# A change to a kernel

A Trainium2 kernel in raw Bass. Each change is traced through the code before it is run; then its result is given, and at the end why.

## The inputs

From the reference program:

~~~python
D_MODEL = 1024
BATCH = 1
SEQ = 512
DEPTH = 1
CHUNK = 64
Q_BLOCK = 128
N_MEM = 256
MIX_WIDTH = D_MODEL
FOX_WIDTH = MIX_WIDTH // 2
HGRN_WIDTH = MIX_WIDTH - FOX_WIDTH
FOX_HEAD_DIM = 64
FOX_HEADS = FOX_WIDTH // FOX_HEAD_DIM
HGRN_KEY_DIM = 128
HGRN_HEADS = HGRN_WIDTH // HGRN_KEY_DIM
HGRN_VAL_DIM = HGRN_WIDTH // HGRN_HEADS
X_HEADS = 4
X_HEAD_DIM = D_MODEL // X_HEADS
D_FF = 4 * D_MODEL
EPS = 1e-6
SPLITS = (FOX_WIDTH, FOX_WIDTH, FOX_WIDTH, FOX_HEADS, HGRN_WIDTH, HGRN_WIDTH, HGRN_WIDTH, HGRN_WIDTH)
IN_COLS = sum(SPLITS)
DEPTH_2 = 2
GRID_W = 64
POOL_WINDOWS = (2, 4, 8, 16)
N_POOL_GROUPS = 4
POOL_GROUP_DIM = D_MODEL // 8
POOL_DIM = N_POOL_GROUPS * POOL_GROUP_DIM
ATT_HEADS = 8
ATT_KV_HEADS = 2
ATT_HEAD_DIM = D_MODEL // 16
ATT_Q_DIM = ATT_HEADS * ATT_HEAD_DIM
ATT_KV_DIM = ATT_KV_HEADS * ATT_HEAD_DIM
ROPE_THETA = 10000.0
EVEN_IN_DIM = POOL_DIM + ATT_Q_DIM + 2 * ATT_KV_DIM
EVEN_MIX_DIM = POOL_DIM + ATT_Q_DIM
MLSTM_HEADS = 8
CONV_K = 5
def setup_inputs(seed=0):
    out = dict(first_inputs(seed))
    for name, value in second_inputs(seed + 1).items():
        if name != "x":
            out[name + "_2"] = value
    return out
def setup_inputs(seed=0):
    import zlib
    import numpy as np
    out = dict(_drawn_inputs(seed))
    spreads = {}
    factors = {'norm_mix_g': 3.332,
     'hgrn_lb_logits': 8.0,
     'hgrn_norm_g': 6.187,
     'norm_x_g': 8.0,
     'norm_mem_g': 8.0,
     'norm_ff_g': 2.985,
     'ev_b_pool_2': 6.106,
     'ev_q_gain_2': 8.0,
     'ev_k_gain_2': 8.0,
     'od_conv_b_2': 25.502}
    for name, (base, spread) in spreads.items():
        noise = np.random.default_rng([zlib.crc32(name.encode()), seed]).standard_normal(out[name].shape)
        drawn = base * np.exp(spread * noise) if base else spread * noise
        out[name] = __import__('jax').numpy.asarray(drawn.astype(out[name].dtype))
    for name, factor in factors.items():
        out[name] = (out[name] * factor).astype(out[name].dtype)
    return out
~~~

## The kernel

This version passes the check below. Parts that the changes do not touch are left out, as marked.

~~~python
from contextlib import ExitStack
import numpy as np
import concourse.bass as bass
from concourse import mybir
F32 = mybir.dt.float32
F32R = mybir.dt.float32r
BF16 = mybir.dt.bfloat16
U32 = mybir.dt.uint32
ALU = mybir.AluOpType
ACT = mybir.ActivationFunctionType
AX = mybir.AxisListType.X
P = 128
D = 1024
S = 512
KC = D // P
TB = S // P
M_MEM = 256
EPS = 1e-6
UC = 256
FF1 = 4096
FF2 = 2816
FOX_H, FOX_D = 8, 64
HG_H = 4
# ... lines 24 to 35 left out
def plan():
    units = []
    def add(w, k0, kc, c0, cols, blocks=2):
        units.append((w, k0, kc, c0, cols, blocks))
# ... lines 40 to 42 left out
    stage("in")
    for c0 in (0, 256, 512, 768):
        add("w_in", 0, KC, c0, UC)
    add("w_in", 0, KC, 1536, P, 1)
# ... lines 47 to 54 stand in the diff
    stage("xq")
    for c0 in range(0, D, UC):
        add("w_xq", 0, KC, c0, UC)
    stage("xo")
    for c0 in range(0, D, UC):
        add("w_xo", 0, KC, c0, UC)
    stage("ff1")
    for g in range(FF1 // D):
        for c0 in range(g * D, (g + 1) * D, UC):
            add("w1", 0, KC, c0, UC)
        for c0 in range(0, D, UC):
            add("w2", g * KC, KC, c0, UC)
    stage("ev_in")
    for c0 in (1024, 512, 768, 0, 256):
        add("ev_w_in_2", 0, KC, c0, UC)
    stage("ev_out")
    for c0 in range(0, D, UC):
        add("ev_w_out_2", 0, KC, c0, UC)
    for layer in range(2):
# ... lines 74 to 84 left out
        for g0 in range(0, FF2, D):
# ... lines 86 to 88 left out
            for c0 in range(0, D, UC):
                add(f"ffn_w2_2.{layer}", g0 // P, min(g0 + D, FF2) // P - g0 // P, c0, UC)
    stage("end")
    return units, at
UNITS, AT = plan()
N_UNITS = len(UNITS)
BLOCK0 = [sum(u[5] for u in UNITS[:n]) for n in range(N_UNITS + 1)]
BY_ACT = [u[0].startswith("ffn_w1") for u in UNITS for _ in range(u[5])]
TAKEN = [sum(not x for x in BY_ACT[:b]) for b in range(len(BY_ACT) + 1)]
# ... lines 98 to 110 stand in the diff
                      ("ff1_u", 32), ("ev_norm", 8), ("ev_mix", 8), ("ff2_0_norm", 8), ("ff2_0_u", 22),
                      ("od_norm", 8), ("od_mix", 8), ("ff2_1_norm", 8), ("ff2_1_u", 22)):
    Q0[_name] = _q
    _q += _count
ATT = {
    "fox": dict(heads=FOX_H, step0=0, pv0=0, pvh=1, q0=Q0["mix"], col0=0),
# ... lines 117 to 140 left out
def add(i, count):
    return count if i is None else i + count
# ... lines 143 to 149 left out
def bass_block_pair(nc, a, out):
    BASE = 16512
    top = [0]
    def place(name, shape, dt, offset=None):
        size = int(np.prod(shape[1:])) * (2 if dt == BF16 else 4)
        if offset is None:
            offset = top[0]
            top[0] += -(-size // 32) * 32
        return nc.alloc_sbuf_tensor_at(name, shape, dt, offset=BASE + offset), offset
    raw = [place(f"raw{i}", [P, KC, UC], F32)[0] for i in range(2)]
    wH = [place(f"wH{i}", [P, KC, UC], F32R)[0] for i in range(2)]
    wL = [place(f"wL{i}", [P, KC, UC], F32R)[0] for i in range(2)]
    xT = place("xT", [P, KC, S], F32)[0]
    hnH, HN = place("hnH", [P, KC, S], F32R)
    hnL = place("hnL", [P, KC, S], F32R)[0]
    uH, UHOFF = place("uH", [P, KC, S], F32R)
    uL, ULOFF = place("uL", [P, KC, S], F32R)
# ... lines 167 to 174 left out
    T, TOFF = [], []
# ... lines 176 to 191 left out
    AR = top[0]
    assert BASE + AR + 57600 <= 229344, AR
    ident = cst[:, C_IDENT, :]
    ones = cst[:, C_ONES, :]
    eps = small[:, 0:1]
# ... lines 197 to 205 left out
    mstat = small[:, 56:64]
    mden = small[:, 64:72]
    hstat = small[:, 72:104]
    hrs = small[:, 104:136]
# ... lines 210 to 227 left out
    gg = place("gg", [P, HG_H, S], F32, AR + 49152)[0]
    pr = [place(f"pr{i}", [P, S], F32, HN + (26624 if i == 3 else 2048 * i))[0] for i in range(PR_RING)]
    pT = [place(f"pT{i}", [P, TB, S], F32, HN + 6144 + 8192 * i)[0] for i in range(2)]
    fpr = R + [ssum, gsum]
    fpT = [place(f"fpT{i}", [P, S], F32, ULOFF + 8192 + 2048 * i)[0] for i in range(4)]
    fbc = T
    frows = nc.dram_tensor("frows", [FOX_H, S], F32, kind="Internal").ap()
    fz = place("fz", [FOX_H, S], F32, TOFF[0])[0]
    frow = [place(f"frow{i}", [FOX_H, S], F32, o)[0] for i, o in enumerate((SQOFF[0], SQOFF[1], TOFF[1]))]
# ... lines 237 to 243 stand in the diff
    kd = place("kd", [P, S], F32, HN + 18432)[0]
    eb = place("eb", [P, S], F32, HN + 20480)[0]
    ed = place("ed", [P, S], F32, HN + 22528)[0]
    kdT = place("kdT", [P, 3, P], F32, HN + 24576)[0]
    st = place("st", [P, 3, P], F32, HN + 26112)[0]
# ... lines 249 to 259 stand in the diff
    adacc = [place(f"adacc{i}", [P, UC], F32, AR + 8192 * ADA_RING + 1024 * i)[0] for i in range(2)]
    pu = place("pu", [P, 4, S + 24], F32, AR)[0]
    evq = place("evq", [P, 5, S], F32, AR + 8704)[0]
    evv = place("evv", [P, TB, P], F32, AR + 18944)[0]
    evf = R[0]
    kdup = place("kdup", [P, 2, S], F32, AR + 20992)[0]
    cosb = place("cosb", [P, S], F32, AR + 25088)[0]
    sinb = place("sinb", [P, S], F32, AR + 27136)[0]
    icnt = place("icnt", [P, 4, S], F32, AR + 29184)[0]
# ... lines 269 to 302 left out
    with ExitStack() as ctx:
        ps = [ctx.enter_context(nc.psum_tensor(f"ps{i}", [P, S], F32)) for i in range(8)]
# ... lines 305 to 308 left out
        blk_done = sem("blk_done")
        blk_taken = sem("blk_taken")
        op_t, op_hi, op_lo = sem("op_t"), sem("op_hi"), sem("op_lo")
# ... lines 312 to 317 left out
        astep = sem("astep")
        gstep = sem("gstep")
        sc_done, mx_done, ex_done, pn_done, tp_done, pt_done, pv_done = (
            sem("sc_done"), sem("mx_done"), sem("ex_done"), sem("pn_done"), sem("tp_done"), sem("pt_done"), sem("pv_done"))
# ... lines 322 to 325 left out
        h_d, h_e, h_q, h_k, h_pl, h_at = sem("h_d"), sem("h_e"), sem("h_q"), sem("h_k"), sem("h_pl"), sem("h_at")
        h_eb, h_qb, h_kd, h_kt, h_kts, h_sp, h_st, h_o, h_os = (
            sem("h_eb"), sem("h_qb"), sem("h_kd"), sem("h_kt"), sem("h_kts"), sem("h_sp"), sem("h_st"), sem("h_o"), sem("h_os"))
        h_sq, h_sum, h_rs, h_t, h_inv, h_bc = sem("h_sq"), sem("h_sum"), sem("h_rs"), sem("h_t"), sem("h_inv"), sem("h_bc")
        mem_in, m_root, m_n, m_tr, m_t = sem("mem_in"), sem("m_root"), sem("m_n"), sem("m_tr"), sem("m_t")
# ... lines 331 to 356 left out
        def _(sp):
            def load(n, value=None, src=None):
                w, k0, kc, c0, c, _ = UNITS[n]
                if n >= 2:
                    sp.wait_ge(w_lo, halves((n if value is None else value) - 1))
                if src is None:
                    src = weight_view(w)[:, k0:k0 + kc, c0:c0 + c]
                sp.dma_start(raw[n % 2][:, 0:kc, 0:c], src).then_inc(raw_in[n % 2], 16)
            def loads(first, last):
                for n in range(first, last):
                    load(n)
# ... lines 368 to 380 left out
            for name, r0 in (("ev_q_gain_2", V_QG), ("ev_k_gain_2", V_KG)):
                for half in range(2):
                    sp.dma_start(vrow[r0:r0 + 1, half * 64:half * 64 + 64], a[name][0:1, :]).then_inc(vec_in, 16)
# ... lines 384 to 386 left out
            def gates_everywhere(h):
                if h >= 2:
                    sp.wait_ge(mx_done, TB * (h - 1))
                sp.dma_start(fbc[h % 2][:], frows[h:h + 1, :].to_broadcast([P, S])).then_inc(f_bc[h % 2], 16)
            loads(0, FOX_UNIT + 2)
# ... lines 392 to 396 left out
            for h in range(2, FOX_H):
                load(FOX_UNIT + h)
                gates_everywhere(h)
# ... lines 400 to 409 stand in the diff
                adav = a["ada_w_2"][layer].rearrange("(k p) n -> p k n", p=P)
                sp.dma_start(adaw[m % ADA_RING][:], adav[:, :, bass.ds(i * (group * UC) + m * UC, UC)]).then_inc(
                    ada_in[m % ADA_RING], 16)
            n0 = AT["ff1"][0]
            w1v, w2v = weight_view("w1"), weight_view("w2")
            sp.wait_ge(op_lo, Q0["x_att"] + 8)
# ... lines 416 to 443 left out
            sp.wait_ge(op_lo, Q0["ev_mix"] + 8)
            gated_ffn(0)
            loads(AT["od_in"][0], AT["od_in"][0] + 2)
            sp.wait_ge(op_lo, Q0["od_norm"] + 8)
            sp.dma_start(hgain[:], a["od_head_gain_2"].rearrange("o h v -> o (h v)").to_broadcast([P, D])).then_inc(gain_in, 16)
# ... lines 449 to 469 left out
        def _(pool):
            def low(n, value=None):
                _, _, kc, _, c, _ = UNITS[n]
                pool.wait_ge(w_hi, (n if value is None else value) + 1)
                for k0, k1 in ((0, kc // 2), (kc // 2, kc)):
                    nc.gpsimd.tensor_tensor(wL[n % 2][:, k0:k1, 0:c], raw[n % 2][:, k0:k1, 0:c],
                                            wH[n % 2][:, k0:k1, 0:c].bitcast(F32), ALU.subtract).then_inc(w_lo, 1)
            def lows(first, last):
                for n in range(first, last):
                    low(n)
            def second_low(name, n, value=None):
                pool.wait_ge(inv_done, NORMS[name] + 1)
                low(n, value)
            lows(0, AT["out"][0] + 1)
            v = 0
            for h in range(HG_H):
                for l, L in enumerate(HG_LEVELS):
                    pool.wait_ge(h_e, v + 1)
# ... lines 488 to 499 stand in the diff
                    if u == 1:
                        second_low("ff1", n0 + u, i * 8 + (n0 + u))
                    else:
                        low(n0 + u, i * 8 + (n0 + u))
            n = AT["ev_in"][0]
            low(n)
            pool.wait_ge(e_inv, 1)
            lows(n + 1, AT["ev_out"][0] + 1)
            pool.wait_ge(ev_in, 64)
            g = 0
            for grp, w in enumerate(WINDOWS):
                pool.wait_ge(blk_taken, TAKEN[BLOCK0[AT["ev_in"][0]] + 7 + grp])
                src, half = pu[:, grp, :], 1
                for lev in range(grp + 1):
# ... lines 514 to 517 left out
                    nc.gpsimd.tensor_tensor(dst[:, 0:n_out], src[:, 0:n_out], src[:, half:half + n_out], ALU.add).then_inc(gstep, 1)
                    g += 1
                    src, half = dst[:], 2 * half
# ... lines 521 to 569 left out
        def _(act):
            acts = [0]
            def chain(ins):
                acts[0] += 1
                ins.then_inc(astep, 1)
                act.wait_ge(astep, acts[0])
            def high(n, i=None, du=0, db=0):
                if n >= N_UNITS:
                    return
                _, _, kc, _, c, _ = UNITS[n]
                act.wait_ge(raw_in[n % 2], add(None if i is None else i * (8 * du), 16 * (n // 2 + 1)))
                if n >= 2:
                    act.wait_ge(blk_done, add(None if i is None else i * db, BLOCK0[n - 1]))
                nc.scalar.activation(wH[n % 2][:, 0:kc, 0:c], raw[n % 2][:, 0:kc, 0:c], ACT.Copy).then_inc(w_hi, 1)
            def squares(name, b, js, gain=None):
                for j in js:
                    act.wait_ge(blk_taken, TAKEN[b + j + 1])
                    for g in range(1 if gain is None else 2):
                        q = SQ0[name] + (j if gain is None else 2 * j + g)
                        if q >= 2:
                            act.wait_ge(sq_added, q - 1)
                        scale = gain(j) if g else 1.0
                        nc.scalar.activation(sq[q % 2][:], xT[:, j, :], ACT.Square, scale=scale).then_inc(sq_done, 1)
# ... lines 593 to 599 left out
            def roots(name):
                act.wait_ge(sum_done, NORMS[name])
                act.wait_ge(inv_done, NORMS[name])
                nc.scalar.activation(root, ps[6][:, 0:4], ACT.Sqrt, bias=eps, scale=1.0 / D).then_inc(root_done, 1)
            def high_op(q, dstH, src, wait, bias=None):
                act.wait_ge(*wait)
                if bias is None:
                    nc.scalar.activation(dstH, src, ACT.Copy).then_inc(op_hi, 1)
                else:
                    nc.scalar.activation(dstH, src, ACT.Identity, bias=bias).then_inc(op_hi, 1)
# ... lines 610 to 618 left out
            def attention(kind):
# ... lines 620 to 622 left out
                for s in range(ns + 7):
                    g = c["step0"] + s
                    if s < ns:
                        i = s % TB
                        act.wait_ge(mx_done, g + 1)
                        act.wait_ge(tp_done, g - PR_RING + 1)
                        m = g % PR_RING
                        nc.scalar.activation(pr[m][:, 0:width], ps[4 + g % 2][:, 0:width], ACT.Exp, bias=nmax[:, m:m + 1],
                                             accum_out=rsum[:, m:m + 1]).then_inc(ex_done, 1)
# ... lines 632 to 641 left out
                    for o in outputs(kind, s - 5):
                        act.wait_ge(pv_done, c["pv0"] + (o + 1 if kind == "cross" else 2 * o + 2))
                        nc.scalar.activation(uH[:, c["col0"] + o, :], ps[o % 2][:], ACT.Copy).then_inc(op_hi, 1)
            def fox_attention():
                ns = FOX_H * TB
                for s in range(ns + 7):
                    if s < ns:
                        m, w = s % PR_RING, (s % TB + 1) * P
                        act.wait_ge(mx_done, s + 1)
                        nc.scalar.activation(fpr[m][:, 0:w], fpr[m][:, 0:w], ACT.Exp, bias=nmax[:, m:m + 1],
                                             accum_out=rsum[:, m:m + 1]).then_inc(ex_done, 1)
# ... lines 653 to 661 left out
                    if s == 10:
                        act.wait_ge(blk_taken, TAKEN[FOX_FILL[0] + 4])
# ... lines 664 to 669 left out
                    if s == 27:
                        act.wait_ge(blk_taken, TAKEN[FOX_FILL[0] + 12])
                        nc.scalar.activation(gq[:], gq[:], ACT.Silu).then_inc(h_act, 1)
                    for o in outputs("fox", s - 5):
                        act.wait_ge(pv_done, 2 * o + 2)
                        nc.scalar.activation(uH[:, o, :], ps[o % 2][:], ACT.Copy).then_inc(op_hi, 1)
# ... lines 676 to 679 left out
            nc.scalar.activation(root, msq, ACT.Sqrt, bias=eps, scale=1.0 / D).then_inc(root_done, 1)
# ... lines 681 to 686 left out
            for u in range(FOX_UNIT):
                high(u + 1)
                if u == 5:
                    act.wait_ge(blk_taken, TAKEN[BLOCK0[5]])
                    chain(nc.scalar.activation(frow[1][:], fz[:], ACT.Abs))
                    chain(nc.scalar.activation(frow[1][:], frow[1][:], ACT.Exp, scale=-1.0))
                    nc.scalar.activation(frow[1][:], frow[1][:], ACT.Ln, bias=ones[0:FOX_H, 0:1]).then_inc(f_l, 1)
            fox_attention()
            act.wait_ge(blk_taken, TAKEN[FOX_FILL[1]])
            nc.scalar.activation(gg[:], gg[:], ACT.Silu).then_inc(h_act, 1)
            nc.scalar.preload_act_table_set("natural_log_exp_and_others")
            v = 0
            for h in range(HG_H):
                for l, L in enumerate(HG_LEVELS):
                    act.wait_ge(h_d, v + 1)
                    z = dd[v % HG_RING][:]
# ... lines 703 to 708 stand in the diff
                    if l == 2:
                        if h:
                            act.wait_ge(h_qb, h)
# ... lines 712 to 719 left out
            hr = dd[0:HG_H]
            act.wait_ge(h_o, HG_H)
            nc.scalar.activation(ho[:, HG_H - 1, :], ps[(HG_H - 1) % 2][:], ACT.Copy).then_inc(h_os, 1)
            act.wait_ge(h_pl, 8 * HG_H)
            for h in range(HG_H):
# ... lines 725 to 750 stand in the diff
            high(n + 2)
            roots("x")
            for u in range(2, 8):
                high(n + u + 1)
# ... lines 755 to 757 left out
            for n in range(*ranges("xq")):
                high(n + 1)
# ... lines 760 to 766 left out
            def squared_relu(i, last=False):
                for u in range(8):
                    if u < 4:
                        for c in range(2):
                            act.wait_ge(blk_done, i * 16 + (b0 + 2 * u + c + 1))
                            act.wait_ge(blk_taken, i * 16 + (t0 + 2 * u + c - 1))
# ... lines 773 to 777 left out
                    if u < 4:
                        for c in range(2):
                            act.wait_ge(blk_taken, i * 16 + (t0 + 2 * u + c + 1))
                            nc.scalar.activation(uH[:, 2 * u + c, :], T[(q0 + c) % 2][:], ACT.Copy).then_inc(op_hi, 1)
# ... lines 782 to 787 left out
            nc.scalar.activation(root, nt1, ACT.Sqrt).then_inc(e_root, 1)
# ... lines 789 to 791 left out
            def head_norm_square(p):
                j = HEAD_ORDER[p]
                act.wait_ge(blk_taken, b + (p + 2 if p else 1))
                nc.scalar.activation(gs[:, j, :], evq[:, j, :], ACT.Square).then_inc(g_sq, 1)
            def head_norm_roots(ps_):
# ... lines 797 to 799 left out
                for p in ps_:
                    nc.scalar.activation(gs[:, HEAD_ORDER[p], :], gs[:, HEAD_ORDER[p], :], ACT.Exp, scale=-0.5).then_inc(g_rs, 1)
# ... lines 802 to 821 left out
            def gated_ffn(layer):
# ... lines 823 to 826 left out
                def pair(p, i=None):
# ... lines 828 to 830 left out
                    for c in range(2):
                        act.wait_ge(blk_done, add(None if i is None else i * 24, b + c + 1))
                        act.wait_ge(blk_taken, add(taken, TAKEN[b] - 1 + c))
                        nc.scalar.activation(R[c][:], ps[(b + c) % 4][:], ACT.Silu).then_inc(silu_done, 1)
                    high(n + 2, i, 12, 24)
                    for c in range(2):
                        act.wait_ge(blk_taken, add(taken, TAKEN[b + 2 + c + 1]))
                        nc.scalar.activation(uH[:, 2 * p + c, :], T[(q0 + c) % 2][:], ACT.Copy).then_inc(op_hi, 1)
# ... lines 839 to 862 left out
            def output_gate(u):
                act.wait_ge(blk_taken, TAKEN[BLOCK0[n + 5 + u] + 2])
# ... lines 865 to 905 left out
            for h in range(ML_H):
                for d in range(2):
# ... lines 908 to 911 left out
                    for j in range(TB):
                        lo, hi = (j * P, S) if d == 0 else (0, (j + 1) * P)
                        row = h + 32 * d
                        nc.scalar.activation(wt[s % 4][j][:], bcr[s % BC_RING][:, lo:hi], ACT.Exp,
                                             bias=ccol[:, j, row:row + 1]).then_inc(l_w, 1)
# ... lines 917 to 937 left out
        def _(dve):
            steps = [0]
            def chain(ins):
                steps[0] += 1
                ins.then_inc(dstep, 1)
                dve.wait_ge(dstep, steps[0])
            def norm_add(name, j, twice=False):
                for g in range(2 if twice else 1):
                    q = SQ0[name] + (2 * j + g if twice else j)
                    acc = (ssum, gsum)[g]
                    if j == 0 and g == 0:
                        dve.wait_ge(sum_done, NORMS[name] - 1)
                    dve.wait_ge(sq_done, q + 1)
                    if j == 0:
                        nc.vector.tensor_copy(acc[:], sq[q % 2][:]).then_inc(sq_added, 1)
                    else:
                        dve.wait_ge(sq_added, q)
                        nc.vector.tensor_tensor(acc[:], acc[:], sq[q % 2][:], ALU.add).then_inc(sq_added, 1)
# ... lines 956 to 985 left out
            def normed_steps(name, gain, q0, shift=None, bank=4):
                dve.wait_ge(bc_done, NORMS[name] + 1)
                def low(j):
                    low_op(q0 + j, hnL[:, j, :], T[(q0 + j) % 2][:], hnH[:, j, :], None if shift is None else shift(j))
# ... lines 990 to 1020 left out
            def attention(kind):
# ... lines 1022 to 1024 left out
                for s in range(ns + 8):
                    g = c["step0"] + s
                    if s < ns:
# ... lines 1028 to 1031 left out
                        nc.vector.tensor_scalar(nmax[:, m:m + 1], nmraw[:, m:m + 1], -1.0, None, ALU.mult).then_inc(mx_done, 1)
# ... lines 1033 to 1039 left out
            def fox_attention(beside):
                ns = FOX_H * TB
                for s in range(ns + 8):
                    if s < ns:
# ... lines 1044 to 1050 left out
                        nc.vector.tensor_scalar(nmax[:, m:m + 1], nmraw[:, m:m + 1], -1.0, None, ALU.mult).then_inc(mx_done, 1)
# ... lines 1052 to 1059 left out
            nc.vector.memset(eps, EPS).then_inc(setup_d, 1)
            dve.wait_ge(cst_in, 16)
            nc.vector.tensor_copy(identb[:], ident).then_inc(setup_d, 1)
            nc.vector.tensor_copy(causalb[:], cst[:, C_CAUSAL, :]).then_inc(setup_d, 1)
            for j in range(KC):
                dve.wait_ge(x_tr, j + 1)
                nc.vector.tensor_copy(xT[:, j, :], ps[6 + j % 2][:]).then_inc(x_cols, 1)
# ... lines 1067 to 1096 left out
            dve.wait_ge(blk_done, b + 9)
            nc.vector.tensor_scalar(fz[:], ps[(b + 8) % 4][0:FOX_H, :], fbias[0:FOX_H, :], None, ALU.add).then_inc(blk_taken, 1)
# ... lines 1099 to 1109 left out
            def recurrence_inputs(s):
                if s % 2 == 1 and 3 <= s < 35:
                    x = (s - 3) // 2
                    bb, c = FOX_FILL[0] + x, x % 4
# ... lines 1114 to 1146 left out
            def level_scores(e):
                h, l = e // 8, e % 8
                dve.wait_ge(h_pl, e + 1)
                if e:
                    dve.wait_ge(h_at, e)
                if l == 0 and h >= 2:
# ... lines 1153 to 1159 stand in the diff
                    part = ps[7][:, c * P:(c + 1) * P]
                    if c == 0:
                        nc.vector.tensor_copy(st[:, 0, :], part).then_inc(h_st, 1)
                    else:
# ... lines 1164 to 1169 stand in the diff
            for h in range(HG_H):
                for l in range(len(HG_LEVELS)):
                    level_exponent(v + 2)
                    level_q(v)
# ... lines 1174 to 1177 left out
                    if l == 0 and h:
                        level_scores(8 * h - 2)
                        level_scores(8 * h - 1)
# ... lines 1181 to 1186 stand in the diff
                            dve.wait_ge(h_kd, h)
                        x = gb[:, h, :].rearrange("p (c t) -> p c t", c=TB)
                        nc.vector.tensor_tensor(ed[:].rearrange("p (c t) -> p c t", c=TB), x[:, :, P - 1:P].to_broadcast([P, TB, P]),
                                                x, ALU.subtract).then_inc(h_t, 1)
                    if l == 3:
                        dve.wait_ge(h_eb, 2 * h + 1)
                        nc.vector.tensor_tensor(qb[:], gq[:, h, :], eb[:], ALU.mult).then_inc(h_qb, 1)
# ... lines 1194 to 1199 stand in the diff
                chain(nc.vector.scalar_tensor_tensor(out=gg[:, h, :], in0=ho[:, h, :], scalar=cols[:, V_HG:V_HG + 1],
                                                     in1=gg[:, h, :], op0=ALU.mult, op1=ALU.mult))
            dve.wait_ge(h_rs, 1)
            chain(nc.vector.tensor_scalar(hstat[:, 16:32], ps[4][:, 0:16], 1.0 / P, EPS, ALU.mult, ALU.add))
            chain(nc.vector.reciprocal(hrs[:, 0:16], hstat[:, 0:16]))
            newton(hrs[:, 0:16], hstat[:, 16:32], hrs[:, 16:32]).then_inc(h_inv, 1)
            for h in range(HG_H):
# ... lines 1207 to 1213 stand in the diff
                dve.wait_ge(m_tr, j + 1)
                if j >= 2:
                    dve.wait_ge(op_lo, Q0["mem"] + j - 1)
# ... lines 1217 to 1238 stand in the diff
            steps_x = normed_steps("x", col(V_X), Q0["x_norm"])
            for u in range(8):
                for c in range(2):
                    bb = b + 2 * u + c
                    if u < 4:
                        take(bb, xk[:, 2 * u + c, :], ps[bb % 4][:, 0:M_MEM])
                    else:
                        take(bb, xv[:, c, (u - 4) * UC:(u - 3) * UC], ps[bb % 4][:, 0:UC])
# ... lines 1247 to 1278 left out
            def plus_one(layer):
                done = (4, 7)[layer]
                dve.wait_ge(mod_done, done)
                half = slice(48 * layer, 48 * layer + 48)
                nc.vector.tensor_scalar(modp[:, half], mod[:, half], 1.0, None, ALU.add).then_inc(mod_done, 1)
                dve.wait_ge(mod_done, done + 1)
            def hidden(u, i):
                for c in range(2):
                    b, q = b0 + 2 * u + c, q0 + 2 * u + c
                    dve.wait_ge(relu_done, i * 8 + (2 * u + c + 1))
                    dve.wait_ge(op_lo, i * 8 + (q - 1))
                    nc.vector.scalar_tensor_tensor(out=T[q % 2][:], in0=ps[b % 4][:], scalar=0.0, in1=R[c][:],
                                                   op0=ALU.max, op1=ALU.mult).then_inc(blk_taken, 1)
                for c in range(2):
                    q = q0 + 2 * u + c
                    dve.wait_ge(op_hi, i * 8 + (q + 1))
                    nc.vector.tensor_tensor(uL[:, 2 * u + c, :], T[q % 2][:], uH[:, 2 * u + c, :].bitcast(F32),
                                            ALU.subtract).then_inc(op_lo, 1)
# ... lines 1297 to 1340 left out
            def rotate(p):
# ... lines 1342 to 1345 left out
                nc.vector.tensor_tensor(evq[:, j, :], evq[:, j, :], T[p % 2][:], ALU.add).then_inc(g_roped, 1)
# ... lines 1347 to 1552 left out
            for o in range(2 * TB):
                tb, half = o // 2, o % 2
# ... lines 1555 to 1557 left out
        def _(pe):
            def bank_free(b, taken=None, silus=None):
                if b < 4:
                    return
                p = last_in_bank(b)
                if BY_ACT[p]:
                    pe.wait_ge(silu_done, add(silus, SILUS[p + 1]))
                else:
                    pe.wait_ge(blk_taken, add(taken, TAKEN[p + 1]))
            def parts(out_ap, wa, xa, first, last):
                (wh, wl), (xh, xl) = wa, xa
                nc.tensor.matmul(out_ap, wh, xh, start=first, stop=False)
                nc.tensor.matmul(out_ap, wh, xl, start=False, stop=False)
                return nc.tensor.matmul(out_ap, wl, xh, start=False, stop=last)
            def unit_ready(n, units=None):
                pe.wait_ge(w_hi, add(units, n + 1))
                pe.wait_ge(w_lo, add(None if units is None else halves(units), halves(n) + 1))
            def unit_whole(n, units=None):
                pe.wait_ge(w_lo, add(None if units is None else halves(units), halves(n + 1)))
            def feature_unit(n, xh, xl, tokens=S, need=None, i=None, du=0, dt=0, ds=0, beside=None, between=None):
                units, taken, silus = (None,) * 3 if i is None else (i * du, i * dt, i * ds)
                unit_ready(n, units)
                kc = UNITS[n][2]
                blocks = range(UNITS[n][5])
                def chunk(c, k):
                    cs = slice(c * P, (c + 1) * P)
                    ins = parts(ps[(BLOCK0[n] + c) % 4][:, 0:tokens], (wH[n % 2][:, k, cs], wL[n % 2][:, k, cs]),
                                (xh[:, k, :], xl[:, k, :]), k == 0, k == kc - 1)
                    if k == kc - 1:
                        ins.then_inc(blk_done, 1)
                if need is None:
                    for c in blocks:
                        if c and between is not None:
                            between()
                        bank_free(BLOCK0[n] + c, taken, silus)
                        for k in range(kc):
                            if c == 0 and k == kc // 2:
                                unit_whole(n, units)
                            chunk(c, k)
                else:
                    for c in blocks:
                        bank_free(BLOCK0[n] + c, taken, silus)
                    for k in range(kc):
                        if beside is not None:
                            beside(k)
                        pe.wait_ge(op_lo, need(k))
                        if k == kc // 2:
                            unit_whole(n, units)
                        for c in blocks:
                            chunk(c, k)
# ... lines 1608 to 1627 left out
            def broadcast(src, bank):
                for tb in range(TB):
                    ins = nc.tensor.matmul(ps[bank][:, tb * P:(tb + 1) * P], src[:, tb:tb + 1].to_broadcast([P, P]), ident,
                                           start=True, stop=True)
                return ins
# ... lines 1633 to 1638 left out
            def chunks_of(q0):
                return lambda k: q0 + k + 1
            def all_chunks_of(q0):
                return lambda k: q0 + KC
            def attention(kind):
# ... lines 1644 to 1657 left out
                def values(h):
                    hp = (h % 2) * 64
                    pe.wait_ge(pt_done, c["step0"] + TB * h + TB)
                    if kind == "cross":
                        for cc in range(2):
                            if h:
                                pe.wait_ge(op_lo, c["q0"] + 2 * (h - 1) + cc + 1)
# ... lines 1665 to 1669 left out
                    if h % 2 == 0 and h >= 4:
                        pe.wait_ge(op_lo, c["q0"] + h // 2 - 1)
# ... lines 1672 to 1702 left out
            nc.tensor.transpose(ps[5][:, 0:V_ROWS], vrow[0:V_ROWS, :], ident[0:V_ROWS, 0:V_ROWS]).then_inc(vec_tr, 1)
            nc.tensor.transpose(ps[5][:, 128:224], brow[0:96, :], ident[0:96, 0:96]).then_inc(vec_tr, 1)
# ... lines 1705 to 1711 left out
            def recurrence_units():
                for u in range(FOX_UNIT, AT["out"][0]):
                    unit_ready(u)
                    unit_whole(u)
                    for c in range(2):
                        b = BLOCK0[u] + c
                        bank_free(b)
                        for k in range(2 * KC if u in (9, 10) else KC):
# ... lines 1720 to 1727 left out
                            else:
                                cs = slice(c * P, (c + 1) * P)
# ... lines 1730 to 1732 left out
                            if last:
                                ins.then_inc(blk_done, 1)
                            if end:
                                yield
            def fox_attention():
                ns = FOX_H * TB
                beside = recurrence_units()
                pe.wait_ge(blk_taken, TAKEN[FOX_FILL[0]])
                for s in range(ns + 4):
                    if s < ns:
# ... lines 1743 to 1745 left out
                        if s >= 2:
                            pe.wait_ge(mx_done, s - 1)
# ... lines 1748 to 1760 left out
                    if 0 <= t < ns:
# ... lines 1762 to 1764 left out
                        if i == 0 and h % 2 == 0 and h >= 4:
                            pe.wait_ge(op_lo, Q0["mix"] + h // 2 - 1)
# ... lines 1767 to 1774 left out
            def head_out(h):
                pe.wait_ge(h_at, 8 * h + 8)
# ... lines 1777 to 1780 left out
                for c in range(TB):
                    cs = slice(c * P, (c + 1) * P)
                    hv = slice(h * P, (h + 1) * P)
                    ins = nc.tensor.matmul(ps[h % 2][:, cs], gi[:, c, hv], at_[h % 2][:, c, :], start=True, stop=(c == 0))
# ... lines 1785 to 1790 stand in the diff
                    e = 8 * h + l
# ... lines 1792 to 1806 stand in the diff
                        pe.wait_ge(h_kd, h + 1)
                        if h:
                            pe.wait_ge(h_kts, h)
                        for c in range(3):
                            ins = nc.tensor.transpose(ps[6][:, c * P:(c + 1) * P], kd[:, c * P:(c + 1) * P], ident)
                        ins.then_inc(h_kt, 1)
                    if l == 6:
# ... lines 1814 to 1816 left out
                        hv = slice(h * P, (h + 1) * P)
                        for c in range(3):
                            ins = nc.tensor.matmul(ps[7][:, c * P:(c + 1) * P], kdT[:, c, :], gi[:, c, hv], start=True, stop=True)
# ... lines 1820 to 1825 stand in the diff
                    ins = nc.tensor.matmul(ps[4][:, 4 * h + tb:4 * h + tb + 1], hr[h][:, tb * P:(tb + 1) * P], ones[:, 0:1],
                                           start=True, stop=True)
# ... lines 1828 to 1847 stand in the diff
                    feature_unit(n + u, memH, memL, M_MEM, need=chunks_of(Q0["mem"]) if u == 0 else None)
                else:
                    token_unit(n + u, memH, memL, ((0,), (1,)))
# ... lines 1851 to 1854 left out
            for u, n in enumerate(range(*ranges("xq"))):
                feature_unit(n, hnH, hnL, need=chunks_of(Q0["x_norm"]) if u == 0 else None)
# ... lines 1857 to 1884 left out
            broadcast(msq, 5).then_inc(bc_done, 1)
# ... lines 1886 to 1910 left out
            pe.wait_ge(blk_taken, TAKEN[BLOCK0[n] + 2])
# ... lines 1912 to 1919 left out
            pe.wait_ge(blk_taken, TAKEN[BLOCK0[AT["ev_out"][0]]])
            attention("grid")
            for j in range(4):
                pe.wait_ge(p_done, j + 1)
                if j >= 2:
                    pe.wait_ge(op_lo, Q0["ev_mix"] + 4 + j - 1)
# ... lines 1926 to 1953 left out
            for u in range(5, 10):
                token_unit(n + u, hnH, hnL)
                if u == 5:
                    pe.wait_ge(blk_taken, TAKEN[BLOCK0[n + 4] + 1])
# ... lines 1958 to 1988 left out
            def out_rows(h, d):
# ... lines 1990 to 1994 left out
                for i in range(TB):
                    dst = ps[6 + i // 2][:, (i % 2) * 129:(i % 2) * 129 + 129]
                    js = range(0, i + 1) if d == 0 else range(i, TB)
# ... lines 1998 to 2025 left out
            beside = values_beside()
# ... lines 2027 to 2042 left out
            for u, n in enumerate(range(*ranges("od_out"))):
                feature_unit(n, uH, uL, need=chunks_of(Q0["od_mix"]) if u == 0 else None,
                             beside=transposes_beside if u == 0 else None)
# ... lines 2046 to 2048 left out
            for o in range(2 * TB):
                tb, half = o // 2, o % 2
# ... lines 2051 to 2055 left out
def constants():
# ... lines 2057 to 2059 left out
    half = np.arange(P) // 64
# ... lines 2061 to 2106 left out
~~~

## The check

Each version is built for the chip and then run in the instruction-level simulator with its race detector on. The run must end, and the outputs must be finite and agree with the reference within bounds. A version can fail by a data race, a semaphore race, a deadlock, NaN or inf, wrong values, a read of memory that it has not written, or a refusal by the build. The simulator fills memory that was never written with NaN and refuses most reads of bytes that still belong to an earlier tile.

## Change 1, to the kernel above

~~~diff
--- before.py
+++ after.py
@@ -47,8 +47,9 @@
     for c0 in (1024, 1280, 2056, 2312, 2568, 2824, 1544, 1800, 3080, 3336):
         add("w_in", 0, KC, c0, UC)
     stage("out")
-    for c0 in range(0, D, UC):
-        add("w_out", 0, KC, c0, UC)
+    for k0 in (0, KC // 2):
+        for c0 in range(0, D, UC):
+            add("w_out", k0, KC // 2, c0, UC)
     stage("xkv")
     for c0 in range(0, 2 * D, UC):
         add("w_xkv", 0, KC, c0, UC)
@@ -98,13 +99,16 @@
 SILUS = [sum(x for x in BY_ACT[:b]) for b in range(len(BY_ACT) + 1)]
 FOX_UNIT = 7
 FOX_FILL = (BLOCK0[FOX_UNIT], BLOCK0[AT["out"][0]])
+OUT_FILL = (BLOCK0[AT["out"][0]], BLOCK0[AT["out"][0] + 4])
 V_FILL = (BLOCK0[AT["od_in"][0] + 10], BLOCK0[AT["od_in"][0] + 13])
 def bank(b):
     if FOX_FILL[0] <= b < FOX_FILL[1]:
         return 2 + b % 2
+    if OUT_FILL[0] <= b < OUT_FILL[1]:
+        return 4 + b % 2
     return 4 + b % 2 if V_FILL[0] <= b < V_FILL[1] else b % 4
 def last_in_bank(b):
-    return b - 2 if FOX_FILL[0] <= b < FOX_FILL[1] or V_FILL[0] + 2 <= b < V_FILL[1] else b - 4
+    return b - 2 if FOX_FILL[0] <= b < OUT_FILL[1] or V_FILL[0] + 2 <= b < V_FILL[1] else b - 4
 Q0 = {}
 _q = 0
 for _name, _count in (("mix_norm", 8), ("mix", 8), ("mem", 8), ("x_norm", 8), ("x_att", 8), ("ff1_norm", 8),
@@ -237,7 +241,7 @@
     gb = place("gb", [P, HG_H, S], F32, UHOFF + 8192)[0]
     lnf = gg
     lvl = place("lvl", [P, 8, P], F32, AR + 8192)[0]
-    ho = place("ho", [P, HG_H, S], F32, AR + 12288)[0]
+    ho = place("ho", [P, HG_H, S], F32, AR)[0]
     dd = R + [place(f"dd{i}", [P, S], F32, HN + 2048 * i)[0] for i in range(HG_RING - 2)]
     at_ = [place(f"at{i}", [P, TB, P], F32, HN + 12288 + 2048 * i)[0] for i in range(2)]
     qb = place("qb", [P, S], F32, HN + 16384)[0]
@@ -249,11 +253,11 @@
     rmask = place("rmask", [P, S], F32, SQOFF[1])[0]
     memH = place("memH", [P, KC, M_MEM], F32R, AR)[0]
     memL = place("memL", [P, KC, M_MEM], F32R, AR + 8192)[0]
-    mtok = place("mtok", [P, 2, D], F32, AR + 49152)[0]
+    mtok = place("mtok", [P, 2, D], F32, AR + 16384)[0]
     xk = place("xk", [P, KC, M_MEM], F32, AR + 16384)[0]
     xv = place("xv", [P, 2, D], F32, AR + 24576)[0]
     xq = place("xq", [P, KC, S], F32, AR + 32768)[0]
-    mdump = place("mdump", [P, D], F32, HN)[0]
+    mdump = place("mdump", [P, D], F32, AR + 12288)[0]
     xdump = place("xdump", [P, D], F32, AR + 20480)[0]
     mT = [place(f"mT{i}", [P, M_MEM], F32, ROFF[i])[0] for i in range(2)]
     adaw = [place(f"adaw{i}", [P, KC, UC], F32, AR + 8192 * i)[0] for i in range(ADA_RING)]
@@ -400,10 +404,10 @@
             load(AT["out"][0])
             sp.wait_ge(op_lo, Q0["mix"] + 4)
             sp.dma_start(lvl[:], a["levels"].rearrange("l s t -> s l t")).then_inc(lvl_in, 16)
-            sp.wait_ge(op_lo, Q0["mix"] + 8)
+            load(AT["out"][0] + 1)
             for mb in range(2):
                 sp.dma_start(mtok[:, mb, :], a["mem"][0, mb * P:(mb + 1) * P, :]).then_inc(mem_in, 16)
-            loads(AT["out"][0] + 1, AT["ff1"][0])
+            loads(AT["out"][0] + 2, AT["ff1"][0])
             def load_ada(layer, i, m):
                 group = ADA_GROUP[layer]
                 sp.wait_ge(ada_acc, i * group + (24 * layer + m + 1))
@@ -488,12 +492,14 @@
                     z = early(dd[v % HG_RING][:], L)
                     nc.gpsimd.tensor_tensor(z, early(gk[:, h, :], L), z, ALU.mult).then_inc(h_k, 1)
                     v += 1
+                    if l == 2:
+                        low(AT["out"][0] + 1 + h)
                     if l == 3:
                         pool.wait_ge(h_eb, 2 * h + 2)
                         if h:
                             pool.wait_ge(h_kt, h)
                         nc.gpsimd.tensor_tensor(kd[:], gk[:, h, :], ed[:], ALU.mult).then_inc(h_kd, 1)
-            lows(AT["out"][0] + 1, AT["ff1"][0])
+            lows(AT["out"][0] + 5, AT["ff1"][0])
             n0 = AT["ff1"][0]
             with pool.Fori(0, 4) as i:
                 for u in range(8):
@@ -703,6 +709,12 @@
                     nc.scalar.activation(early(z, L), early(z, L), ACT.Exp, scale=-1.0)
                     nc.scalar.activation(late(z, L), late(z, L), ACT.Exp).then_inc(h_e, 1)
                     v += 1
+                    if l == 1:
+                        high(AT["out"][0] + 1 + h)
+                    if l == 5 and h in (1, 2):
+                        act.wait_ge(mem_in, 32)
+                        nc.scalar.activation(mdump[:], mtok[:, h - 1, :], ACT.Square, accum_out=mstat[:, h - 1:h]).then_inc(astep, 1)
+                        acts[0] += 1
                     if l == 3 and h:
                         act.wait_ge(h_o, h)
                         nc.scalar.activation(ho[:, h - 1, :], ps[(h - 1) % 2][:], ACT.Copy).then_inc(h_os, 1)
@@ -725,26 +737,27 @@
                 act.wait_ge(h_os, h + 1)
                 nc.scalar.activation(hr[h][:], ho[:, h, :], ACT.Square).then_inc(h_sq, 1)
             nc.scalar.activation(warm, eps, ACT.Sqrt)
+            act.wait_ge(astep, acts[0])
+            nc.scalar.activation(mstat[:, 4:6], mstat[:, 0:2], ACT.Sqrt, bias=eps, scale=1.0 / D).then_inc(m_root, 1)
             act.wait_ge(h_sum, HG_H)
             nc.scalar.activation(hstat[:, 0:16], ps[4][:, 0:16], ACT.Sqrt, bias=eps, scale=1.0 / P).then_inc(h_rs, 1)
             for h in range(HG_H):
                 tq[0] += 1
                 high_op(Q0["mix"] + 4 + h, uH[:, 4 + h, :], T[h % 2][:], (op_t, tq[0]))
-            n = AT["out"][0]
+            n = AT["out"][0] + 4
             high(n + 1)
-            act.wait_ge(mem_in, 32)
-            for mb in range(2):
-                chain(nc.scalar.activation(mdump[:], mtok[:, mb, :], ACT.Square, accum_out=mstat[:, mb:mb + 1]))
-            nc.scalar.activation(mstat[:, 4:6], mstat[:, 0:2], ACT.Sqrt, bias=eps, scale=1.0 / D).then_inc(m_root, 1)
+            def memory_high(js):
+                for j in js:
+                    high_op(Q0["mem"] + j, memH[:, j, :], mT[j % 2][:], (m_t, j + 1))
+            memory_high(range(0, 4))
             high(n + 2)
-            for half in range(2):
-                high(n + 3 + half)
-                for j in range(4 * half, 4 * half + 4):
-                    high_op(Q0["mem"] + j, memH[:, j, :], mT[j % 2][:], (m_t, j + 1))
-                squares("x", BLOCK0[n], range(2 * half, 2 * half + 2))
-            m = AT["xkv"][0]
+            memory_high(range(4, KC))
+            squares("x", BLOCK0[n], range(0, 2))
+            high(n + 3)
+            squares("x", BLOCK0[n], range(2, 4))
+            high(n + 4)
             squares("x", BLOCK0[n], range(4, 6))
-            high(m + 1)
+            high(n + 5)
             squares("x", BLOCK0[n], range(6, KC))
             nc.scalar.activation(warm, eps, ACT.Sqrt)
             n = AT["xkv"][0]
@@ -1153,7 +1166,7 @@
                     dve.wait_ge(h_o, h - 1)
                 nc.vector.copy_predicated(at_[h % 2][:],
                                           lvl[:, l, :].bitcast(U32).rearrange("p (a c) -> p a c", a=1).to_broadcast([P, TB, P]),
-                                          ps[2 + e % 4][:].rearrange("p (c t) -> p c t", c=TB)).then_inc(h_at, 1)
+                                          ps[2 + e % 2][:].rearrange("p (c t) -> p c t", c=TB)).then_inc(h_at, 1)
             def states(h):
                 dve.wait_ge(h_sp, h + 1)
                 for c in range(3):
@@ -1164,6 +1177,10 @@
                         dve.wait_ge(h_st, 3 * h + c)
                         nc.vector.scalar_tensor_tensor(out=st[:, c, :], in0=st[:, c - 1, :], scalar=eb[:, c * P + P - 1:c * P + P],
                                                        in1=part, op0=ALU.mult, op1=ALU.add).then_inc(h_st, 1)
+            def residual_beside(j):
+                bb = OUT_FILL[0] + j
+                dve.wait_ge(blk_done, bb + 1)
+                nc.vector.tensor_tensor(xT[:, j, :], ps[bank(bb)][:], xT[:, j, :], ALU.add).then_inc(blk_taken, 1)
             level_exponent(0)
             level_exponent(1)
             v = 0
@@ -1181,6 +1198,10 @@
                         states(h - 1)
                     elif l:
                         level_scores(8 * h + l - 1)
+                    if l == 1 and h:
+                        residual_beside(2 * h - 1)
+                    if l == 5:
+                        residual_beside(2 * h)
                     v += 1
                     if l == 1:
                         if h:
@@ -1194,6 +1215,7 @@
             level_scores(8 * HG_H - 2)
             level_scores(8 * HG_H - 1)
             states(HG_H - 1)
+            residual_beside(KC - 1)
             dve.wait_ge(h_act, 3)
             for h in range(HG_H):
                 dve.wait_ge(h_os, h + 1)
@@ -1207,7 +1229,7 @@
                 dve.wait_ge(h_bc, h + 1)
                 if h >= 2:
                     dve.wait_ge(op_lo, Q0["mix"] + 4 + h - 1)
-                nc.vector.tensor_tensor(T[h % 2][:], ps[(5, 6, 7, 2)[h]][:], gg[:, h, :], ALU.mult).then_inc(op_t, 1)
+                nc.vector.tensor_tensor(T[h % 2][:], ps[(5, 6, 7, 4)[h]][:], gg[:, h, :], ALU.mult).then_inc(op_t, 1)
                 low_op(Q0["mix"] + 4 + h, uL[:, 4 + h, :], T[h % 2][:], uH[:, 4 + h, :])
             n, b = AT["out"]
             def memory_chunk(j):
@@ -1217,22 +1239,19 @@
                 nc.vector.tensor_scalar(mT[j % 2][:], ps[4 + j % 4][:, 0:M_MEM], cols[:, V_MEM + j:V_MEM + j + 1], None,
                                         ALU.mult).then_inc(m_t, 1)
                 low_op(Q0["mem"] + j, memL[:, j, :], mT[j % 2][:], memH[:, j, :])
+            dve.wait_ge(m_root, 1)
+            chain(nc.vector.reciprocal(mstat[:, 2:4], mstat[:, 4:6]))
+            for mb in range(2):
+                nc.vector.tensor_scalar(mtok[:, mb, :], mtok[:, mb, :], mstat[:, 2 + mb:3 + mb], None, ALU.mult).then_inc(m_n, 1)
+            b = OUT_FILL[1]
             for j in range(KC):
                 residual(b + j, j)
-                if j == 1:
-                    dve.wait_ge(m_root, 1)
-                    chain(nc.vector.reciprocal(mstat[:, 2:4], mstat[:, 4:6]))
-                    for mb in range(2):
-                        nc.vector.tensor_scalar(mtok[:, mb, :], mtok[:, mb, :], mstat[:, 2 + mb:3 + mb], None, ALU.mult).then_inc(m_n, 1)
-                if j in (3, 5):
-                    for jj in range(2 * j - 6, 2 * j - 2):
+                if j in (1, 3):
+                    for jj in range(2 * j - 2, 2 * j + 2):
                         memory_chunk(jj)
-                if j in (3, 5):
-                    norm_add("x", j - 3)
-                    norm_add("x", j - 2)
-                if j == 6:
-                    norm_add("x", 4)
-                    norm_add("x", 5)
+                if j in (3, 5, 6):
+                    norm_add("x", {3: 0, 5: 2, 6: 4}[j])
+                    norm_add("x", {3: 1, 5: 3, 6: 5}[j])
             norm_add("x", 6)
             norm_add("x", 7)
             n, b = AT["xkv"]
@@ -1785,6 +1804,23 @@
                     if c:
                         ins = nc.tensor.matmul(ps[h % 2][:, cs], st[:, c - 1, :], qb[:, cs], start=False, stop=True)
                 ins.then_inc(h_o, 1)
+            def output_beside():
+                pe.wait_ge(mx_done, FOX_H * TB)
+                pe.wait_ge(op_lo, Q0["mix"] + 4)
+                for u in range(AT["out"][0], AT["out"][0] + 4):
+                    unit_ready(u)
+                    unit_whole(u)
+                    for c in range(2):
+                        b = BLOCK0[u] + c
+                        cs = slice(c * P, (c + 1) * P)
+                        bank_free(b)
+                        for k in range(KC // 2):
+                            ins = parts(ps[bank(b)][:], (wH[u % 2][:, k, cs], wL[u % 2][:, k, cs]), (uH[:, k, :], uL[:, k, :]),
+                                        k == 0, k == KC // 2 - 1)
+                            if k == KC // 2 - 1:
+                                ins.then_inc(blk_done, 1)
+                            yield
+            beside = output_beside()
             v = 0
             for h in range(HG_H):
                 for l in range(8):
@@ -1792,15 +1828,16 @@
                     if l < 7:
                         pe.wait_ge(h_q, v + 1)
                         pe.wait_ge(h_k, v + 1)
-                    if e >= 4:
-                        pe.wait_ge(h_at, e - 3)
+                    if e >= 2:
+                        pe.wait_ge(h_at, e - 1)
                     for c in range(TB):
                         cs = slice(c * P, (c + 1) * P)
                         z = dd[v % HG_RING][:, cs]
                         k_, q_ = (z, z) if l < 7 else (gk[:, h, cs], gq[:, h, cs])
-                        ins = nc.tensor.matmul(ps[2 + e % 4][:, cs], k_, q_, start=True, stop=True)
+                        ins = nc.tensor.matmul(ps[2 + e % 2][:, cs], k_, q_, start=True, stop=True)
                     ins.then_inc(h_pl, 1)
                     v += l < 7
+                    next(beside, None)
                     if l == 1 and h:
                         head_out(h - 1)
                     if l == 4:
@@ -1820,6 +1857,7 @@
                         ins.then_inc(h_sp, 1)
             head_out(HG_H - 1)
             hr = dd[0:HG_H]
+            pe.wait_ge(blk_taken, TAKEN[OUT_FILL[1]])
             for h in range(HG_H):
                 pe.wait_ge(h_sq, h + 1)
                 for tb in range(TB):
@@ -1828,20 +1866,18 @@
                 ins.then_inc(h_sum, 1)
             pe.wait_ge(h_inv, 1)
             for h in range(HG_H):
-                broadcast(hrs[:, 4 * h:4 * h + 4], (5, 6, 7, 2)[h]).then_inc(h_bc, 1)
-            n = AT["out"][0]
-            feature_unit(n, uH, uL, need=all_chunks_of(Q0["mix"]))
-            for u in range(1, 4):
-                feature_unit(n + u, uH, uL)
-                if u == 3:
-                    break
-                pe.wait_ge(m_n, 2)
-                for j in range(4 * u - 4, 4 * u):
-                    if j >= 4:
-                        pe.wait_ge(op_lo, Q0["mem"] + j - 3)
-                    for mb in range(2):
-                        ins = nc.tensor.transpose(ps[4 + j % 4][:, mb * P:(mb + 1) * P], mtok[:, mb, j * P:(j + 1) * P], ident)
-                    ins.then_inc(m_tr, 1)
+                broadcast(hrs[:, 4 * h:4 * h + 4], (5, 6, 7, 4)[h]).then_inc(h_bc, 1)
+            n = AT["out"][0] + 4
+            for u in range(4):
+                feature_unit(n + u, uH[:, KC // 2:KC, :], uL[:, KC // 2:KC, :], need=chunks_of(Q0["mix"] + 4) if u == 0 else None)
+                if u < 2:
+                    pe.wait_ge(m_n, 2)
+                    for j in range(4 * u, 4 * u + 4):
+                        if j >= 4:
+                            pe.wait_ge(op_lo, Q0["mem"] + j - 3)
+                        for mb in range(2):
+                            ins = nc.tensor.transpose(ps[4 + j % 4][:, mb * P:(mb + 1) * P], mtok[:, mb, j * P:(j + 1) * P], ident)
+                        ins.then_inc(m_tr, 1)
             n = AT["xkv"][0]
             for u in range(8):
                 if u < 4:
~~~

### Trace

1. The diff, hunk by hunk:
 - plan: "out" becomes eight units of kc=4 (k0=0, then k0=4).
 - `OUT_FILL`, `bank`, `last_in_bank`: the first 8 out blocks use PSUM banks 4/5.
 - Placement: `ho` to AR, `mtok` to AR+16384, `mdump` to AR+12288.
 - SP: `mtok` DMA and unit loads come earlier.
 - Pool: `low` inside the level loop.
 - ACT: `high` and the memory squares inside the level loop; the tail is reordered.
 - DVE: level scores use banks 2/3; `residual_beside`; broadcast bank 2 becomes 4; memory chunks are rescheduled.
 - PE: `output_beside`, the two-bank score ring, a `blk_taken` wait before the head sums, second-half units.

2. Numbers. Stage "in" has 4+1+10 units, so out starts at unit 15. BLOCK0[5]=9, BLOCK0[7]=13, BLOCK0[15]=29. OUT_FILL=(29,37); units 19..22 hold blocks 37..44; xkv starts at unit 23, block 45 (formerly 37). Units grow by 4 and blocks by 8, so slot parity n%2 and bank b%4 of everything later are unchanged. `raw_in` for unit 16 is 16*9=144: loads 0,2,..,16 are nine. It agrees.

3. Bank map. Block 29 uses bank 5, 30 uses 4, 31 uses 5. `last_in_bank(31)=29`, the same bank. For 29 and 30 it names 27 and 28, in other banks; does anything hold 4/5? `output_beside` first waits `mx_done` for all 32 fox steps, and `mx_done` follows DVE's read of each step's scores; the fox exponent reads `fpr`, not PSUM. Block 37 goes to bank 1 with last=33; bank 1's real last user is `head_out(3)`, copied out under `h_os` before the squares whose `h_sq` PE awaits. Closed.

4. Generator count: 4 units × 2 blocks × 4 k = 32 yields, against 32 calls of `next(beside, None)`. Block j ends at e=4j+3; the last chunk falls at e=31. Each group starts with k==0 and stops at k==3. It stays open in bank 4 or 5 while other matmuls go to banks 0-3, 6, 7, so no `first_mm` clears its bits; the Trainium skill's PSUM page limits that clear to the output's own bank.

5. Score ring: PE writes `ps[2 + e % 2]` after `h_at >= e-1`, meaning score e-2 was read. e=2 needs 1, e=31 needs 30. Could the tighter ring deadlock? e=7 needs `h_at` 6, from `level_scores(5)` at DVE (0,6). e=8 needs 7, from `level_scores(6)` at DVE (1,0), which needs only h_pl 7. e=9 needs `level_scores(7)`, also at (1,0). No cycle.

6. Residuals beside: `residual_beside(2h)` at DVE (h,5) needs block 2h, finished at e=8h+3, which needs level scores 8h+1 from DVE (h,2). `residual_beside(2h-1)` at (h,1) needs e=8h-1. PE's block 2 starts at e=8 and needs block 0 taken at DVE (0,5); block 3 at e=12 needs block 1, taken at (1,1); block 7 at e=28 needs block 5, taken at (3,1). Index 7 is taken after the loop. `blk_taken` thus rises in block order.

7. Weights: ACT `high(16+h)` at (h,1) waits `blk_done` BLOCK0[15+h]: 29, 31, 33, 35. The 31 comes at e=7, 33 at e=15, 35 at e=23, each the end of the previous head. PE e=7 needs h_e, h_k and h_q for v=6; ACT at (1,1) has passed v=8 and Pool is still before `low(17)` at (1,2). No stall cycle. PE needs unit 16 at e=8; Pool lowered it at (0,2). Unit 18, needed at e=24, is raised at ACT (2,1). Unit 19 is raised at (3,1). The tail then does 20, 21, 22, 23, 24, and the following line does `high(n + 2)`=25. Pool resumes with `lows(20, ..)`. No gap or repeat.

8. SP: `load(16)` waits for unit 14's low; then the two `mem` DMAs; `load(17)` waits for unit 15's low, issued before Pool's loop. None waits for anything later.

9. Buffers. `ho` AR..8192, `lvl` 8192..12288, `mdump` 12288..16384, `mtok` 16384..24576: disjoint. Does `mtok` hit a live gate tensor? The placements of the fox and gate tensors are left out; 57344 bytes hold seven 8192-byte tensors, consistent with three fox ones first and `gg` at 49152. The fox ones are dead once SP passes `op_lo` mix+4. The upper 4096 bytes of `mtok` and AR..8192 during the recurrence cannot be confirmed from the printed lines.

10. `memH` (AR) over `ho`: ACT writes it after `op_t` for all four heads, which DVE issues after its `gg` products; ACT's own squares raise `h_sq`, which PE awaits before the `h_sum` that ACT waits for. `memL` over `lvl` and `mdump`: DVE waits `m_root`, which follows `act.wait_ge(h_o, HG_H)`, and so PE's wait on the last `h_at` for the reads of `lvl`, and follows `act.wait_ge(astep, acts[0])` for `mdump`. `xk` over `mtok`: DVE had `m_tr` for all eight chunks. `mT` over `hr`: h_sum, h_rs order the PE reads first. Closed.

11. Memory squares on ACT at (1,5),(2,5): `mem_in` 32 comes first, then the accumulator outputs to mstat columns 0 and 1; the increments reach `astep` without an immediate wait, but the later wait covers them before the Sqrt reads. Both write `mdump`, which nobody reads; the second follows the first through `h_e` at (1,6), which DVE awaits in `level_q(13)` before `level_exponent(16)` raises the `h_d` that ACT awaits at (2,2).

12. Head norms: sums go to bank 4 after `blk_taken` TAKEN[37], so blocks 34 and 36 of bank 4 are read. Broadcasts use 5,6,7,4 after `h_inv`; ACT's read of bank 4 precedes via h_rs, DVE's own read precedes h_inv. DVE reads the same tuple. The memory transposes into 4..7 follow unit 19, whose last chunk waits `op_lo` mix+8, after all four products.

13. Second half: `need=chunks_of(mix+4)` gives mix+5..mix+8 for uH chunks 4..7; weights with k0=4 match. `output_beside` reads only chunks 0..3, while `gb` occupies uH's upper 8192 bytes; no overlap. `residual` adds to an xT already holding the first half; ordering runs through PE's TAKEN[37] wait and `blk_done`.

14. Tail order. DVE: residuals 0,1, chunks 0-3, residuals 2,3, chunks 4-7, norm_add 0,1. ACT: high 20, memory 0-3, high 21 (blk_done 39), memory 4-7, squares 0,1, high 22 (41), squares 2,3. PE: unit 19, transposes 0-3, unit 20, transposes 4-7 (`op_lo` mem+1.. from chunk 0), unit 21, unit 22. Chunk 4 needs residual 3, block 40, unit 20, high 20: available. Squares 2 waits for the first norm_add, which waits only for squares 0. Squares 4,5 and norm_add 4,5 at j=6 need unit 22, raised before squares 2. Consistent to the end.

15. Weighing: every count and ring closes. The riskiest new access is the early `mtok` DMA, closed by `sp.wait_ge(op_lo, Q0["mix"] + 4)` as far as fox tensors lie there; the left-out placements are the remaining doubt. The forecast is that the version passes.

Verdict before the run: it passes the check (chance of passing: 82 in 100).

### Result

The version passed the check. It also gave the right result on a Trainium2 chip.

## Why change 1 passed

A near version failed with a data race:

~~~text
PsumBankConflict: PSUM bank conflict (core 0): DVE READ(ps2) and the earlier PE WRITE(ps2) both use PSUM bank 2, partitions 0-31, and nothing orders them: the earlier instruction is PE instruction #1470 and engine DVE is only synchronized with PE instructions through #1458.
Prior Instruction I-9441 :  PE Matmult out=[dt.float32@ps2_set:[[512, 128], [1, 512]]] in=[dt.float32r@uH_58_set+2560:[[4096, 128], [1, 512]], dt.float32r@wL1_54_set+384:[[2048, 128], [1, 128]]] start_tensor_calc=False stop_tensor_calc=False tile_size=(128, 128) tile_position=(0, 0) 
[cut]
~~~

From that version to this one:

~~~diff
--- before.py
+++ after.py
@@ -1230,5 +1230,5 @@
                 if h >= 2:
                     dve.wait_ge(op_lo, Q0["mix"] + 4 + h - 1)
-                nc.vector.tensor_tensor(T[h % 2][:], ps[(5, 6, 7, 2)[h]][:], gg[:, h, :], ALU.mult).then_inc(op_t, 1)
+                nc.vector.tensor_tensor(T[h % 2][:], ps[(5, 6, 7, 4)[h]][:], gg[:, h, :], ALU.mult).then_inc(op_t, 1)
                 low_op(Q0["mix"] + 4 + h, uL[:, 4 + h, :], T[h % 2][:], uH[:, 4 + h, :])
             n, b = AT["out"]
@@ -1867,5 +1867,5 @@
             pe.wait_ge(h_inv, 1)
             for h in range(HG_H):
-                broadcast(hrs[:, 4 * h:4 * h + 4], (5, 6, 7, 2)[h]).then_inc(h_bc, 1)
+                broadcast(hrs[:, 4 * h:4 * h + 4], (5, 6, 7, 4)[h]).then_inc(h_bc, 1)
             n = AT["out"][0] + 4
             for u in range(4):
~~~

Unit 19 now starts chunk by chunk: `need=chunks_of(Q0["mix"] + 4)`. Its blocks 37 and 38 use banks 1 and 2, and its first matmuls need only `op_lo` at mix+5, when head 0 alone is finished. A product read from bank 2 for head 3 would then still be pending. The near version had that, with `(5, 6, 7, 2)[h]`. Its message names a DVE read of ps2 and a PE write with `uH` offset 2560 (chunk 5) and `wL1` offset 384 (k=1, c=1): block 38, after head 1's low. The read is likely head 3's `gg` product.

The old kernel also used bank 2, but `need=all_chunks_of(Q0["mix"])` held the unit until all four products were lowered. Removing that wait is what makes the bank number matter.

Bank 4 is safe. `pe.wait_ge(blk_taken, TAKEN[OUT_FILL[1]])` shows that the first-half sums there were read. ACT's and DVE's reads of the head sums precede `h_inv`. The next writer, the memory transpose into `ps[4 + j % 4]`, follows unit 19, whose k=3 waits for mix+8, so after head 3's product.

The deciding rule is the message's bank conflict; the Trainium skill's PSUM page likewise says two engines on one bank and quadrant collide.

The trace in hindsight. The forecast was right. Steps 12 and 13 hold the deciding facts: broadcasts in 5,6,7,4, and `op_lo` mix+8 only at unit 19's last chunk. The trace never says that bank 2 would have met block 38, and step 15 ranks the `mtok` DMA as riskiest, which the near version does not support.

Step 14 is false in "Squares 4,5 and norm_add 4,5 at j=6 need unit 22": squares 4,5 read residuals 4,5, blocks 41 and 42, unit 21; only the adds at j=6 follow block 43 of unit 22.

Steps 3 and 9 rested on left-out lines: the fox use of banks 4 and 5, and the tensors at AR. The simulator's pass settles both for the simulator.

To carry over. When a wait for all chunks becomes a wait per chunk, list the PSUM banks the unit writes at its first chunk and check each against reads that only the old full wait had ordered.
